# Two-layer trunk: gated recurrence, spatial gating and chunk-causal latent attention

A Trainium2 kernel in Tile, and a series of changes to it. Each change is traced through the code, then its result is given.

The kernel runs `DEPTH` = 2 layers over 1024 tokens of width 1024, worked on in eight tiles of 128 tokens. Operands are split into a high and a low F32R part, and `mm3` adds three products of the parts into PSUM. `Slots` and `bank` hand out long-lived SBUF and PSUM tiles while the code is traced, and `SM` hands out the 48 columns of the tile `ring` in turn. The recurrent branch comes as closures from `lru_steps` that wait in the list `pend` and are issued by `drain` between projections. The framework orders each read after the writes traced before it and each overwrite after the reads traced before it; `keep` additionally holds chosen instructions in program order.

## The inputs

The reference program's inputs, by name, type and shape:

~~~text
x: float32 [1, 1024, 1024]
positions: int32 [1, 1024]
pre_norm_g: float32 [2, 1024]
w_in: float32 [2, 1024, 2272]
conv_w: float32 [2, 4, 384]
conv_b: float32 [2, 384]
lru_wa: float32 [2, 6, 64, 64]
lru_ba: float32 [2, 384]
lru_wx: float32 [2, 6, 64, 64]
lru_bx: float32 [2, 384]
lru_lambda: float32 [2, 384]
q_norm_g: float32 [2, 192]
w_uq: float32 [2, 192, 576]
kv_norm_g: float32 [2, 128]
w_ukv: float32 [2, 128, 768]
sgu_norm_g: float32 [2, 256]
sgu_norm_b: float32 [2, 256]
sgu_w: float32 [2, 4, 128, 128]
sgu_b: float32 [2, 4, 128]
branch_norm_g: float32 [2, 1024]
w_out: float32 [2, 1024, 1024]
post_norm_g: float32 [2, 1024]
~~~

## The kernel

This version passes the check below. Parts that the changes do not touch are left out, as marked.

~~~python
import numpy as np
import concourse.bass as bass
import concourse.tile as tile
from concourse import mybir
from concourse.masks import make_identity
F32 = mybir.dt.float32
F32R = mybir.dt.float32r
BF16 = mybir.dt.bfloat16
I32 = mybir.dt.int32
AF = mybir.ActivationFunctionType
ALU = mybir.AluOpType
AX = mybir.AxisListType
T = 1024
D = 1024
NT = T // 128
DEPTH = 2
EPS = 1e-6
HEADS = 6
SCALE = float(np.float32(96.0) ** np.float32(-0.5))
C_XA, C_GA, C_LAT, C_GB, C_U, C_V, C_GC = 0, 384, 768, 1120, 1504, 1760, 2016
W_ROWS = (0, 128, 256, 768, 896, 384, 512, 640)
YA, YC, YB = 0, 3, 5
RSQ = -1.0 / 8192
TWO_PI = 2.0 * np.pi
EXP_C = (1.0, 0.5, 1.0 / 6, 1.0 / 24, 1.0 / 120, 1.0 / 720, 1.0 / 5040)
def _cut(value, lowest_bit):
    q = 2.0 ** lowest_bit
    return float(np.floor(value / q) * q)
NR, NF, NH = 33, 7, 3
W_ON_V = (C_U, C_GC)
Q_ON_V = ((0, 0), (0, 1), (1, 1), (4, 0))
Y_ON_V = (2, 4, 5, 6, 8, 9, 13, 14, 16, 19, 20, 21, 23)
WO_ON_V = (1, 4, 5)
EARLY = (20, 22)
class Slots:
    def __init__(self, pool, count, width, dt, name):
        self.free_list = [pool.tile([128, width], dt, name=f"{name}{i}") for i in range(count)]
        self.owner, self.retired = {}, []
    def take(self, shape):
        t = self.free_list.pop(0)
        if len(t.shape) == len(shape) == 3:
            self.owner[id(t)] = (t, t)
            return t
        n = 1
        for d in shape[1:]:
            n *= d
        v = t[:, 0:n]
        if len(shape) == 3:
            v = v.rearrange("p (a b) -> p a b", b=shape[2])
        elif len(shape) == 4:
            v = v.rearrange("p (a b c) -> p a b c", b=shape[2], c=shape[3])
        self.owner[id(v)] = (v, t)
        return v
    def give(self, v):
        t = self.owner.pop(id(v))[1]
        if not any(t is r for r in self.retired):
            self.free_list.append(t)
    def lend(self, t):
        self.retired = [r for r in self.retired if r is not t]
        self.free_list.append(t)
    def retire(self, t):
        self.retired.append(t)
        self.free_list = [r for r in self.free_list if r is not t]
    def idle(self, t):
        return not any(t is o for _, o in self.owner.values())
def trunk_kernel(tc, A, out):
    nc = tc.nc
    keep = tc.keep_in_program_order
    V, S_, G, PE = nc.vector, nc.scalar, nc.gpsimd, nc.tensor
    cst = tc.alloc_tile_pool(name="cst", bufs=1)
    dram = tc.alloc_tile_pool(name="dram", bufs=1, space=bass.MemoryType.DRAM)
    pps = tc.alloc_tile_pool(name="pps", bufs=1, space=bass.MemoryType.PSUM)
    banks = {"P2": [pps.tile([128, 1024], F32, name=f"pw{i}") for i in range(2)],
             "P1": [pps.tile([128, 512], F32, name=f"pa{i}") for i in range(4)]}
# ... lines 75 to 86 left out
    def bank(kind):
        turn[kind] = (turn[kind] + 1) % len(banks[kind])
        return banks[kind][turn[kind]]
    ring = cst.tile([128, 48, 8], F32, name="ring")
    ring_at = [0]
    def SM(n):
        ring_at[0] = (ring_at[0] + 1) % 48
        return ring[:, ring_at[0], 0:n]
    def mm3(ps, sh, sl, mh, ml, start, stop):
        PE.matmul(ps, lhsT=sh, rhs=mh, start=start, stop=False)
        PE.matmul(ps, lhsT=sh, rhs=ml, start=False, stop=False)
        PE.matmul(ps, lhsT=sl, rhs=mh, start=False, stop=stop)
    def rsqrt(ms, n, out=None):
        x, y, u = SM(n), SM(n), SM(n)
        V.tensor_scalar(out=x, in0=ms, scalar1=EPS, scalar2=None, op0=ALU.add)
        V.tensor_scalar(out=y.bitcast(I32), in0=x.bitcast(I32), scalar1=-0.5,
                        scalar2=float(0x5F3759DF), op0=ALU.mult, op1=ALU.add)
        for c in (3.0, 12.0, 768.0):
# ... lines 105 to 109 left out
            V.scalar_tensor_tensor(out=y, in0=u, scalar=c, in1=y, op0=ALU.subtract, op1=ALU.mult)
        if out is not None:
            V.tensor_scalar(out=out, in0=y, scalar1=RSQ, scalar2=None, op0=ALU.mult)
        return y
    ident = cst.tile([128, 128], F32, name="ident")
    make_identity(nc, ident)
    ones = cst.tile([128, 1], F32, name="ones")
    V.memset(ones, 1.0)
    mask_a = cst.tile([1, 128], BF16, name="mask_a")
    mask_b = cst.tile([1, 64], BF16, name="mask_b")
    V.memset(mask_a, 0.0)
    V.memset(mask_a[:, 0:64], 1.0)
    V.memset(mask_b, -1e30)
    Y = cst.tile([128, 8, T], F32, name="Y")
    MQ = cst.tile([128, T], F32, name="MQ")
    par = cst.tile([128, 80], F32, name="par")
    hb = cst.tile([128, 12], F32, name="hb")
    k2 = cst.tile([128, 6], F32, name="k2")
    m2k2 = cst.tile([128, 6], F32, name="m2k2")
    CK = cst.tile([128, NT, 16], F32, name="CK")
    SK = cst.tile([128, NT, 16], F32, name="SK")
    pg = cst.tile([128, DEPTH * 8], F32, name="pg")
    bst = cst.tile([128, NT, 6], F32, name="bst")
    mv = cst.tile([128, NT, 2], F32, name="mv")
    msa, msb, msc, ra, rc, rb = [cst.tile([128, NT], F32, name=s) for s in ("msa", "msb", "msc", "ra", "rc", "rb")]
    tails = cst.tile([128, 3, 4], F32, name="tails")
    rt = cst.tile([128, 2, 64], F32, name="rt")
    RS = Slots(cst, NR, 1024, F32R, "R")
    FS = Slots(cst, NF, 1024, F32, "F")
    HS = Slots(cst, NH, 512, F32, "H")
    YS = Slots(cst, 0, 1024, F32, "Y")
    yrow = [Y[:, r] for r in range(8)]
    yhalf = [Y[:, 2 * i:2 * i + 2, 0:512] for i in range(4)]
    x1_dram = dram.tile([T, D], F32, name="x1")
    def load_x(src, t):
        x = FS.take((128, 2, 512))
        nc.sync.dma_start(out=x, in_=src[t * 128:(t + 1) * 128, :].rearrange("p (a b) -> p a b", b=512))
        return x
    def load_bcast(src):
        g = FS.take((128, 2, 512))
        nc.sync.dma_start(out=g.rearrange("p a b -> p (a b)"), in_=src.partition_broadcast(128))
        V.tensor_scalar(out=g, in0=g, scalar1=RSQ, scalar2=None, op0=ALU.mult)
        return g
    def load_pre_gain():
        st = HS.take((128, 128))
        V.memset(st, 0.0)
        nc.sync.dma_start(out=st[0:DEPTH * 8, :], in_=A["pre_norm_g"].rearrange("l (k p) -> (l k) p", p=128))
        pp = bank("P1")
        PE.transpose(pp[:, 0:128], st, ident)
        V.tensor_copy(pg, pp[:, 0:DEPTH * 8])
        HS.give(st)
    def load_params():
        prow = HS.take((128, 128))
        V.memset(prow, 0.0)
        for r, n, src in (
            (0, 24, A["conv_w"].rearrange("l t (f p) -> (l t f) p", p=128)),
            (24, 6, A["conv_b"].rearrange("l (f p) -> (l f) p", p=128)),
            (30, 6, A["lru_ba"].rearrange("l (f p) -> (l f) p", p=128)),
            (36, 6, A["lru_bx"].rearrange("l (f p) -> (l f) p", p=128)),
            (42, 6, A["lru_lambda"].rearrange("l (f p) -> (l f) p", p=128)),
            (48, 16, A["branch_norm_g"].rearrange("l (f p) -> (l f) p", p=128)),
            (64, 8, A["sgu_b"].rearrange("l g p -> (l g) p")),
            (72, 2, A["q_norm_g"][:, 0:128]),
            (74, 2, A["kv_norm_g"]),
        ):
            nc.sync.dma_start(out=prow[r:r + n, :], in_=src)
        for d in (0, 64):
            nc.sync.dma_start(out=prow[76:78, d:d + 64], in_=A["q_norm_g"][:, 128:192])
        return prow
    def turn_params(prow):
        pp = bank("P1")
        keep(PE.transpose(pp[:, 0:128], prow, ident))
        keep(V.tensor_copy(par, pp[:, 0:80]))
        HS.give(prow)
    def softplus_consts():
        V.tensor_scalar(out=hb, in0=par[:, 30:42], scalar1=0.5, scalar2=None, op0=ALU.mult)
        lam = par[:, 42:48]
        n = 6
        ab, kf, r, p, e, z, w = [SM(n) for _ in range(7)]
        V.tensor_scalar(out=ab, in0=lam, scalar1=-1.0, scalar2=None, op0=ALU.mult)
        V.tensor_tensor(out=ab, in0=ab, in1=lam, op=ALU.min)
        V.tensor_scalar(out=ab, in0=ab, scalar1=-80.0, scalar2=None, op0=ALU.max)
        V.tensor_scalar(out=kf, in0=ab, scalar1=float(1 / np.log(2)), scalar2=None, op0=ALU.mult)
        V.tensor_scalar(out=kf, in0=kf, scalar1=12582912.0, scalar2=None, op0=ALU.add)
        V.tensor_scalar(out=kf, in0=kf, scalar1=-12582912.0, scalar2=None, op0=ALU.add)
        ln2h = _cut(np.log(2), -14)
        V.scalar_tensor_tensor(out=r, in0=kf, scalar=-ln2h, in1=ab, op0=ALU.mult, op1=ALU.add)
        V.scalar_tensor_tensor(out=r, in0=kf, scalar=-float(np.log(2) - ln2h), in1=r, op0=ALU.mult, op1=ALU.add)
        V.tensor_scalar(out=p, in0=r, scalar1=EXP_C[-1], scalar2=None, op0=ALU.mult)
        for c in EXP_C[-2::-1]:
            V.scalar_tensor_tensor(out=p, in0=p, scalar=c, in1=r, op0=ALU.add, op1=ALU.mult)
        V.tensor_scalar(out=p, in0=p, scalar1=1.0, scalar2=None, op0=ALU.add)
        V.tensor_scalar(out=kf, in0=kf, scalar1=127.0, scalar2=None, op0=ALU.add)
        V.tensor_scalar(out=e.bitcast(I32), in0=kf, scalar1=8388608.0, scalar2=None, op0=ALU.mult)
        V.tensor_tensor(out=e, in0=e, in1=p, op=ALU.mult)
        V.tensor_scalar(out=z, in0=e, scalar1=2.0, scalar2=None, op0=ALU.add)
        V.reciprocal(out=z, in_=z)
        V.tensor_tensor(out=z, in0=z, in1=e, op=ALU.mult)
        V.tensor_tensor(out=w, in0=z, in1=z, op=ALU.mult)
        V.tensor_scalar(out=p, in0=w, scalar1=1.0 / 17, scalar2=None, op0=ALU.mult)
        for c in (15, 13, 11, 9, 7, 5, 3):
            V.scalar_tensor_tensor(out=p, in0=p, scalar=1.0 / c, in1=w, op0=ALU.add, op1=ALU.mult)
        V.scalar_tensor_tensor(out=p, in0=p, scalar=1.0, in1=z, op0=ALU.add, op1=ALU.mult)
        V.tensor_scalar(out=k2, in0=lam, scalar1=-1.0, scalar2=0.0, op0=ALU.mult, op1=ALU.max)
        V.scalar_tensor_tensor(out=k2, in0=p, scalar=2.0, in1=k2, op0=ALU.mult, op1=ALU.add)
        V.tensor_scalar(out=k2, in0=k2, scalar1=2.0, scalar2=None, op0=ALU.mult)
        V.tensor_scalar(out=m2k2, in0=k2, scalar1=-2.0, scalar2=None, op0=ALU.mult)
    def rope_tables():
        pos_i = cst.tile([128, NT], I32, name="pos_i")
        nc.sync.dma_start(out=pos_i, in_=A["positions"].rearrange("b (t p) -> p (b t)", p=128),
                          allow_slow_non_contiguous=True)
        frow = cst.tile([128, 16], F32, name="frow")
        nc.sync.dma_start(out=frow, in_=A["inv_freq"].partition_broadcast(128))
        pos = SM(NT)
        keep(V.tensor_copy(pos, pos_i))
        W = FS.take((128, 8, NT * 16))
        ang, q1, q2, t2, r, s2 = [W[:, i].rearrange("p (t f) -> p t f", f=16) for i in range(6)]
# ... lines 227 to 235 left out
        def nearest(dst, src, k):
            V.tensor_scalar(out=dst, in0=src, scalar1=float(k), scalar2=None, op0=ALU.mult)
            V.tensor_scalar(out=dst, in0=dst, scalar1=12582912.0, scalar2=None, op0=ALU.add)
            V.tensor_scalar(out=dst, in0=dst, scalar1=-12582912.0, scalar2=None, op0=ALU.add)
        def axpy(dst, q, c, src):
            V.scalar_tensor_tensor(out=dst, in0=q, scalar=-c, in1=src, op0=ALU.mult, op1=ALU.add)
# ... lines 242 to 257 left out
        TQ = FS.take((128, NT, 128))
# ... lines 259 to 261 left out
        for h in range(2):
            ps = bank("PL")
            for t in range(4):
                PE.transpose(ps[:, t * 128:(t + 1) * 128], TQ[:, h * 4 + t, :], ident)
            V.tensor_copy(MQ[:, h * 512:(h + 1) * 512], ps)
        FS.give(TQ)
    def row_rsqrt(xs, cols=((0, 1024),), order=lambda i: i):
        n = len(xs) * len(cols)
        ms = SM(n)
        for i in range(n):
            q = HS.take((128, 512))
            c = slice(*cols[i // len(xs)])
            order(S_.activation(q.bitcast(BF16)[:, c], xs[i % len(xs)].rearrange("p a b -> p (a b)")[:, c],
                                AF.Square, scale=1.0 / 32, accum_out=ms[:, i:i + 1]))
            HS.give(q)
        if len(cols) > 1:
            V.scalar_tensor_tensor(out=ms[:, 0:1], in0=ms[:, 0:1], scalar=ms[:, 1:2], in1=ms[:, 2:3], op0=ALU.add,
                                   op1=ALU.add)
        return rsqrt(ms[:, 0:len(xs)], len(xs))
    def prenorm(xs, ns, order=lambda i: i, eng=None):
        r = row_rsqrt(xs, order=order)
        for i, (x, n) in enumerate(zip(xs, ns)):
            (eng or V).tensor_scalar(out=n, in0=x, scalar1=r[:, i:i + 1], scalar2=RSQ, op0=ALU.mult, op1=ALU.mult)
        return ns
    def turn_pair(l, xn, hT, pair, slots):
        half, o = pair // 2, (pair % 2) * 256
        for kk in range(4):
            ps = bank("P1")
            pv = ps.rearrange("p (k t) -> p k t", k=2)
            for j in range(2):
                for i in range(2):
                    PE.transpose(pv[:, j, i * 128:(i + 1) * 128],
                                 xn[i][:, kk // 2, (2 * (kk % 2) + j) * 128:(2 * (kk % 2) + j + 1) * 128], ident)
            h, lo = hT[half][kk]
            for j in range(2):
                hs = h[:, j, o:o + 256]
                g = pg[:, l * 8 + 2 * kk + j:l * 8 + 2 * kk + j + 1]
                S_.activation(hs, pv[:, j], AF.Copy, scale=g)
                V.scalar_tensor_tensor(out=lo[:, j, o:o + 256], in0=pv[:, j], scalar=g, in1=hs.bitcast(F32),
                                       op0=ALU.mult, op1=ALU.subtract)
        for x in xn:
            slots.give(x)
    def new_hT():
        return [(RS.take((128, 2, 512)), RS.take((128, 2, 512))) for _ in range(4)]
    def split(src, h, lo, eng=None):
        S_.activation(h, src, AF.Copy)
        (eng or G).tensor_tensor(out=lo, in0=src, in1=h.bitcast(F32), op=ALU.subtract)
    class W:
        def __init__(self, l, c0, n, per, now=True):
            self.n, self.per, self.parts, self.staged, self.eng = n, per, [], [], V if c0 in W_ON_V else G
            for q in range(8 // per):
                st = FS.take((128, per, n))
                nc.sync.dma_start(out=st, in_=A["w_in"][l, q * per * 128:(q + 1) * per * 128, c0:c0 + n]
                                  .rearrange("(k p) c -> p k c", p=128))
                self.staged.append(st)
                if now:
                    self.split()
        def split(self, order=lambda i: i):
            for st in self.staged:
                h, lo = RS.take((128, self.per, self.n)), RS.take((128, self.per, self.n))
                order(S_.activation(h, st, AF.Copy))
                self.eng.tensor_tensor(out=lo, in0=st, in1=h.bitcast(F32), op=ALU.subtract)
                FS.give(st)
                self.parts.append((h, lo))
            self.staged = []
        def __call__(self, k):
            h, lo = self.parts[k // self.per]
            return h[:, k % self.per], lo[:, k % self.per]
        def give(self):
            for p in self.parts:
                for t in p:
                    RS.give(t)
    def feat(ps, hT, w, m, half, ts=slice(0, 512)):
        for k in range(8):
            wh, wl = w(k)
            hh, hl = hT[half][k // 2]
            mm3(ps[:, ts], wh[:, m * 128:(m + 1) * 128], wl[:, m * 128:(m + 1) * 128], hh[:, k % 2, ts],
                hl[:, k % 2, ts], k == 0, k == 7)
    def toks(hT, w, t, n, kind="P1"):
        ps = bank(kind)
        for k in range(8):
            wh, wl = w(k)
            hh, hl = hT[t // 4][k // 2]
            o = (t % 4) * 128
            mm3(ps[:, 0:n], hh[:, k % 2, o:o + 128], hl[:, k % 2, o:o + 128], wh, wl, k == 0, k == 7)
        return ps
    def gate_in(ps, yf, half):
        th = HS.take((128, 512))
        S_.activation(th, ps, AF.Tanh, scale=0.5)
        yv = Y[:, yf, half * 512:(half + 1) * 512]
        V.scalar_tensor_tensor(out=yv, in0=th, scalar=1.0, in1=ps, op0=ALU.add, op1=ALU.mult)
        HS.give(th)
    def load_gates(l):
        st = FS.take((128, 2, 3, 128))
        V.memset(st, 0.0)
        for g, name in enumerate(("lru_wa", "lru_wx")):
            for hh in range(2):
                nc.sync.dma_start(out=st[hh * 64:(hh + 1) * 64, g, :, hh * 64:(hh + 1) * 64],
                                  in_=A[name][l].rearrange("(f e) i j -> e i f j", e=2)[hh])
        h, lo = RS.take((128, 2, 3, 128)), RS.take((128, 2, 3, 128))
        keep(S_.activation(h, st, AF.Copy))
        keep(V.tensor_tensor(out=lo, in0=st, in1=h.bitcast(F32), op=ALU.subtract))
        FS.give(st)
        return h, lo
    def conv(l, f, half, ps, xc):
        c0 = half * 512
        def w(j):
            return par[:, l * 12 + j * 3 + f:l * 12 + j * 3 + f + 1]
        S_.activation(xc[:, c0:c0 + 512], ps, AF.Identity, scale=w(3), bias=par[:, 24 + l * 3 + f:25 + l * 3 + f])
        if half == 0:
            V.tensor_copy(tails[:, f, 0:3], ps[:, 509:512])
        for s in (1, 2, 3):
            o = xc[:, c0 + s:c0 + 512]
            V.scalar_tensor_tensor(out=o, in0=ps[:, 0:512 - s], scalar=w(3 - s), in1=o, op0=ALU.mult, op1=ALU.add)
            if half == 1:
# ... lines 377 to 379 left out
    def lru_steps(l, f, xc, gw):
        c = l * 3 + f
        st = {}
        def parts():
            st["h"], st["l"] = RS.take((128, 1024)), RS.take((128, 1024))
            split(xc, st["h"], st["l"], V)
        def gates(half):
            hs = slice(half * 512, (half + 1) * 512)
            for g in range(2):
                if half == 0:
                    st["t%d" % g] = FS.take((128, 1024))
                ps = bank("PG")
                mm3(ps, gw[0][:, g, f], gw[1][:, g, f], st["h"][:, hs], st["l"][:, hs], True, True)
                S_.activation(st["t%d" % g][:, hs], ps, AF.Tanh, scale=0.5, bias=hb[:, g * 6 + c:g * 6 + c + 1])
            if half == 1:
                RS.give(st["h"])
                RS.give(st["l"])
        def e1():
            st["v"], st["a"] = FS.take((128, 1024)), FS.take((128, 1024))
            S_.activation(st["v"], st["t0"], AF.Tanh, scale=k2[:, c:c + 1], bias=k2[:, c:c + 1])
            S_.activation(st["a"], st["t0"], AF.Exp, scale=m2k2[:, c:c + 1], bias=m2k2[:, c:c + 1])
        def e2():
            a, v, e = st["a"], st["v"], st["t0"]
            V.tensor_scalar(out=a, in0=a, scalar1=1.0, scalar2=None, op0=ALU.add)
            V.scalar_tensor_tensor(out=e, in0=v, scalar=1.0, in1=a, op0=ALU.add, op1=ALU.mult)
        def e3():
            a, v, e = st["a"], st["v"], st["t0"]
            V.scalar_tensor_tensor(out=e, in0=e, scalar=4.0, in1=a, op0=ALU.subtract, op1=ALU.mult)
            V.tensor_scalar(out=a, in0=e, scalar1=-0.5, scalar2=-1.0, op0=ALU.mult, op1=ALU.add)
            S_.activation(v, v, AF.Sqrt)
        def e4():
            e, v, gx = st["t0"], st["v"], st["t1"]
            V.tensor_tensor(out=e, in0=e, in1=v, op=ALU.mult)
            V.scalar_tensor_tensor(out=gx, in0=gx, scalar=1.0, in1=xc, op0=ALU.add, op1=ALU.mult)
            FS.give(v)
            FS.give(xc)
        def e5():
            e, gx = st["t0"], st["t1"]
            V.scalar_tensor_tensor(out=e, in0=e, scalar=-0.25, in1=gx, op0=ALU.mult, op1=ALU.mult)
            V.tensor_tensor_scan(out=gx, data0=st["a"], data1=e, initial=0.0, op0=ALU.mult, op1=ALU.add)
            FS.give(e)
            FS.give(st["a"])
        def e6():
            V.scalar_tensor_tensor(out=Y[:, YA + f, :], in0=st["t1"], scalar=0.5, in1=Y[:, YA + f, :],
                                   op0=ALU.mult, op1=ALU.mult)
            FS.give(st["t1"])
        return [parts, lambda: gates(0), lambda: gates(1), e1, e2, e3, e4, e5, e6]
    pend = []
    def drain(n=1):
        for _ in range(n):
            if pend:
                pend.pop(0)()
    def stats(f0, n, ms, t0, width, eng, kind):
        sq = []
        for j in range(n):
# ... lines 435 to 437 left out
            if j:
                eng.tensor_tensor(out=sq[0], in0=sq[0], in1=q, op=ALU.add)
                HS.give(q)
        ps = bank(kind)
        for i in range(4):
            PE.matmul(ps[:, i:i + 1], lhsT=sq[0][:, i * 128:(i + 1) * 128], rhs=ones,
                      start=True, stop=True)
        HS.give(sq[0])
        V.tensor_scalar(out=ms, in0=ps[:, 0:4],
# ... lines 447 to 449 left out
    load_pre_gain()
    xn = [load_x(A["x"][0], t) for t in range(2)]
    ws = {0: W(0, 0, 256, 4)}
    xn += [load_x(A["x"][0], t) for t in range(2, 4)]
    hT = [new_hT()]
    x4 = [load_x(A["x"][0], t) for t in range(4, NT)]
    ws[1] = W(0, 256, 256, 4, now=False)
    prow = load_params()
    prenorm(xn[:2], xn[:2])
    turn_pair(0, xn[:2], hT, 0, FS)
    prenorm(xn[2:], xn[2:])
    for p in range(2):
        prenorm(x4[2 * p:2 * p + 2], x4[2 * p:2 * p + 2], keep, G)
    turn_pair(0, xn[2:], hT, 1, FS)
    ws[1].split(keep)
    turn_params(prow)
    xn, xs = x4, FS
    for l in range(DEPTH):
        xc, last, gw = {}, [], []
        def group(g, half):
            pss = [bank("PF") for m in range(2)]
            if g == 0:
                for p in range(2):
                    for m in range(2):
                        feat(pss[m], hT, ws[g], m, half, slice(p * 256, (p + 1) * 256))
            for m in range(2):
                f = 2 * g + m
                ps = pss[m]
                if g:
                    feat(ps, hT, ws[g], m, half)
                if f < 3:
                    if half == 0:
                        xc[f] = FS.take((128, 1024))
                    conv(l, f, half, ps, xc[f])
                    if half == 1:
                        steps = lru_steps(l, f, xc[f], gw)
                        pend.extend(steps[:-1])
                        last.append(steps[-1])
                else:
                    gate_in(ps, YA + f - 3, half)
                drain(3)
            if half == 1:
                ws[g].give()
        group(0, 0)
        hT.append(new_hT())
        for p in range(2):
            turn_pair(l, xn[2 * p:2 * p + 2], hT, 2 + p, xs)
        if l:
            for r in yrow[3:]:
                FS.lend(r)
        else:
            for r in yrow[:3]:
                FS.retire(r)
        if l:
            ws[1] = W(l, 256, 256, 4)
        gw.extend(load_gates(l))
        ws[2] = W(l, 512, 256, 4, now=False)
        ws[2].split(*([keep] if l == 0 else []))
        group(1, 0)
        if l == 0:
            softplus_consts()
        group(0, 1)
        group(1, 1)
        w = W(l, C_U, 512, 2)
        group(2, 0)
        group(2, 1)
        pend.extend(last)
        pend.append(lambda: [RS.give(t) for t in gw])
        for r in yrow[3:5]:
            FS.retire(r)
        vg, ug, gg = [], [], []
        def bgain(j):
            return par[:, 48 + l * 8 + j:49 + l * 8 + j]
        sg = HS.take((128, 2, 256))
        nc.sync.dma_start(out=sg[:, 0], in_=A["sgu_norm_g"][l].partition_broadcast(128))
        nc.sync.dma_start(out=sg[:, 1], in_=A["sgu_norm_b"][l].partition_broadcast(128))
        vparts = {}
        def sgu_norm(half):
            r = rsqrt(mv[:, half * 4:half * 4 + 4, 1], 4)
            for i in range(4):
                t = half * 4 + i
                V.tensor_scalar(out=vg[half][:, i], in0=vg[half][:, i], scalar1=mv[:, t, 0:1], scalar2=r[:, i:i + 1],
                                op0=ALU.subtract, op1=ALU.mult)
        def sgu_affine(half):
            V.scalar_tensor_tensor(out=vg[half], in0=vg[half], scalar=RSQ, in1=sg[:, 0:1].to_broadcast([128, 4, 256]),
                                   op0=ALU.mult, op1=ALU.mult)
            V.tensor_tensor(out=vg[half], in0=vg[half], in1=sg[:, 1:2].to_broadcast([128, 4, 256]), op=ALU.add)
            vparts[half] = RS.take((128, 4, 256)), RS.take((128, 4, 256))
            split(vg[half], *vparts[half], G)
            FS.give(vg[half])
        def sgu_mix(half):
            h, lo = vparts[half]
            for g in range(4):
                cs = slice(g * 64, (g + 1) * 64)
                ps = bank("PG")[:, 0:256]
                mm3(ps, swh[:, g * 128:(g + 1) * 128], swl[:, g * 128:(g + 1) * 128], h[:, :, cs], lo[:, :, cs],
                    True, True)
                uv = ug[half][:, :, cs]
                V.scalar_tensor_tensor(out=uv, in0=ps.rearrange("p (n c) -> p n c", c=64),
                                       scalar=par[:, 64 + l * 4 + g:65 + l * 4 + g], in1=uv,
                                       op0=ALU.add, op1=ALU.mult)
            RS.give(h)
            RS.give(lo)
        wgc = W(l, C_GC, 256, 4)
        for t in range(NT):
            if t % 4 == 0:
                vg.append(FS.take((128, 4, 256)))
                ug.append(FS.take((128, 4, 256)))
            ps = toks(hT, w, t, 512, "P8")
            v = vg[t // 4][:, t % 4]
            S_.activation(v, ps[:, 256:512], AF.Gelu_apprx_tanh)
# ... lines 561 to 563 left out
            if t == 3:
                pend.extend([lambda: sgu_norm(0), lambda: sgu_affine(0)])
            drain(2)
        w.give()
# ... lines 568 to 572 left out
        for g in range(4):
            PE.transpose(swp[:, g * 128:(g + 1) * 128], sw[:, g], ident)
        HS.give(sw)
        swt = RS.take((128, 2, 512))
        swh, swl = swt[:, 0], swt[:, 1]
        split(swp[:, 0:512], swh, swl, V)
        if l == 0:
            rope_tables()
        pend.extend([lambda: sgu_norm(1), lambda: sgu_affine(1), lambda: sgu_mix(0), lambda: sgu_mix(1)])
        w, wl = wgc, W(l, C_LAT, 352, 2)
        for t in range(NT):
            if t % 4 == 0:
                gg.append(FS.take((128, 4, 256)))
            ps = toks(hT, w, t, 256, "PK")
            th = HS.take((128, 256))
            S_.activation(th, ps[:, 0:256], AF.Tanh, scale=0.5)
# ... lines 589 to 596 left out
        def sgu_gate(half):
            V.scalar_tensor_tensor(out=ug[half], in0=ug[half], scalar=0.5, in1=gg[half], op0=ALU.mult, op1=ALU.mult)
            for i in range(4):
                S_.activation(gg[half][:, i], ug[half][:, i], AF.Square, scale=1.0 / 16,
                              accum_out=msc[:, half * 4 + i:half * 4 + i + 1])
            FS.give(gg[half])
        def ratios():
            rsqrt(msa, NT, ra)
            rsqrt(msc, NT, rc)
            q = SM(NT)
            V.scalar_tensor_tensor(out=q, in0=msa, scalar=EPS, in1=ra, op0=ALU.add, op1=ALU.mult)
            V.tensor_tensor(out=rc, in0=q, in1=rc, op=ALU.mult)
        def gain_a():
            for j in range(3):
                V.tensor_scalar(out=Y[:, YA + j], in0=Y[:, YA + j], scalar1=bgain(j), scalar2=None, op0=ALU.mult)
        def sgu_out(half):
            assert all(FS.idle(r) for r in yrow[3:5])
            for i in range(4):
                t = half * 4 + i
                V.tensor_scalar(out=ug[half][:, i], in0=ug[half][:, i], scalar1=rc[:, t:t + 1], scalar2=None,
                                op0=ALU.mult)
            for j in range(2):
                ps = bank("PM")[:, 0:512]
                for i in range(4):
                    PE.transpose(ps[:, i * 128:(i + 1) * 128], ug[half][:, i, j * 128:(j + 1) * 128], ident)
                S_.activation(Y[:, YC + j, half * 512:(half + 1) * 512], ps, AF.Copy, scale=bgain(6 + j))
            FS.give(ug[half])
# ... lines 624 to 678 left out
        def load_uq(r0, n, gcol):
# ... lines 680 to 684 left out
            for o, i, c in ((96, 80, 16), (112, 64, 16), (0, 0, 96)):
                V.tensor_scalar(out=st[:, :, o:o + c], in0=st[:, :, i:i + c], scalar1=g, scalar2=RSQ, op0=ALU.mult,
                                op1=ALU.mult)
            i = len(uq)
# ... lines 689 to 699 left out
        nc.sync.dma_start(out=st, in_=A["w_ukv"][l])
        V.tensor_scalar(out=st, in0=st, scalar1=par[:, 74 + l:75 + l], scalar2=RSQ, op0=ALU.mult, op1=ALU.mult)
        ukh, ukl = RS.take((128, 2, 6, 64)), RS.take((128, 2, 6, 64))
        sv = st.rearrange("p (h s c) -> p s h c", s=2, c=64)
        for s in range(2):
            split(sv[:, s], ukh[:, s], ukl[:, s], V)
        FS.give(st)
        vs, vt, qs, kbs = {}, [], {}, {0: kb}
        def values(t):
            ps = bank("P1")
            ts = slice(t * 128, (t + 1) * 128)
            mm3(ps[:, 0:384], kvh[:, ts], kvl[:, ts], ukh[:, 1].rearrange("p h c -> p (h c)"),
                ukl[:, 1].rearrange("p h c -> p (h c)"), True, True)
            if t % 2 == 0:
                vs["a", t // 2] = RS.take((128, 2, 4, 128))
# ... lines 715 to 723 left out
        def more_keys(p):
            kb = kbs.setdefault(p, [])
            while len(kb) < 2:
                kb.append((RS.take((128, 1024)), RS.take((128, 1024))))
                for i in range(2):
                    S_.activation(kb[-1][i][64:128], kb0[i][64:128].bitcast(F32), AF.Copy)
        def keys(p):
            kb = kbs[p % 2]
            for half in range(2):
# ... lines 733 to 735 left out
                wl = ukl[:, 0, 2 * p:2 * p + 2].rearrange("p h c -> p (h c)")
                mm3(ps, wh, wl, kvh[:, hs], kvl[:, hs], True, True)
                for e in range(2):
                    src = ps[e * 64:(e + 1) * 64]
                    kh, kl = kb[e]
                    S_.activation(kh[0:64, hs], src, AF.Copy)
                    V.tensor_tensor(out=kl[0:64, hs], in0=src, in1=kh[0:64, hs].bitcast(F32), op=ALU.subtract)
            if p == 2:
                for t in (ukh, ukl, kvh, kvl):
                    RS.give(t)
        def drop_keys(p):
            for e in kbs[p]:
                for t in e:
                    RS.give(t)
        def queries(h, half):
            hs = slice(half * 512, (half + 1) * 512)
            ps = bank("PU" if not vt else "PT")
            mm3(ps, uq[0][h], uq[1][h], qh0[:, hs], ql0[:, hs], True, False)
            PE.matmul(ps, lhsT=uq[2][h], rhs=q1[:, hs], start=False, stop=False)
            PE.matmul(ps, lhsT=uq[3][h], rhs=q1[:, hs], start=False, stop=True)
            qm = HS.take((128, 512))
            V.tensor_tensor(out=qm, in0=ps, in1=MQ[:, hs], op=ALU.mult)
            q = RS.take((128, 2, 512))
            split(qm, q[:, 0], q[:, 1], V if (h, half) in Q_ON_V else G)
            HS.give(qm)
            qs[h, half] = q
            if (h, half) == (HEADS - 1, 1):
                for t in (*uqs, qh0, ql0, q1):
                    RS.give(t)
        probs = {}
        def scores(h, j):
            kh, kl = kbs[h // 2 % 2][h % 2]
            q = qs[h, j // 2]
            if j < 2:
                pair = FS.take((128, 2, 512))
                pw = bank("P2")
            else:
                pair = None
            res = []
            for i in (2 * j, 2 * j + 1):
                n = (i + 1) * 128
                o = (i % 4) * 128
                sh, sl = q[:, 0, o:o + 128], q[:, 1, o:o + 128]
                ps = bank("P2") if j >= 2 else pw[:, (i % 2) * 512:(i % 2 + 1) * 512]
                step = n // 2 if n == 640 else 512
                for c0 in range(0, n, step):
                    w = max(256, min(step, n - c0))
                    diag = c0 <= i * 128 < c0 + step
                    o0 = c0 // step * 512
                    mm3(ps[:, o0:o0 + w], sh, sl, kh[:, c0:c0 + w], kl[:, c0:c0 + w], True, not diag)
                    if diag:
                        d0 = o0 + i * 128 - c0 + 64
                        PE.matmul(ps[:, d0:d0 + 64], lhsT=mask_a, rhs=mask_b, start=False, stop=True)
                if step < 512:
                    sv = ps.rearrange("p (a b) -> p a b", b=512)[:, :, 0:step]
                else:
                    sv = ps[:, 0:n].rearrange("p (a b) -> p a b", a=1)
                mx, sm, rs = SM(1), SM(1), SM(1)
                V.tensor_reduce(out=mx, in_=sv, axis=AX.XY, op=ALU.max, negate=True)
                p = FS.take((128, 1024)) if j >= 2 else pair[:, i % 2]
                S_.activation(p[:, 0:n].rearrange("p (a b) -> p a b", a=sv.shape[1]), sv, AF.Exp, bias=mx, accum_out=sm)
                V.reciprocal(out=rs, in_=sm)
                G.tensor_scalar(out=p[:, 0:n], in0=p[:, 0:n], scalar1=rs, scalar2=1.0, op0=ALU.mult, op1=ALU.mult)
                res.append(p)
            probs[h, j] = res, [pair] if j < 2 else res
            if j % 2 == 1:
                RS.give(q)
            if j == 3 and h in (3, 5):
                drop_keys(h // 2 % 2)
        def mixv(h, j):
            p, held = probs.pop((h, j))
            nb = 2 * j + 2
            o = bank("PO")
            for b0 in range(0, nb, 2):
                ps = bank("PT")
                pv = ps.rearrange("p (b q) -> p b q", b=2)
                end = b0 == nb - 2
                for c, b in ((0, b0 + 1), (1, b0)):
                    for i in range(2):
                        if not (end and c == 0 and i == 0):
                            PE.transpose(pv[:, c, i * 128:(i + 1) * 128], p[i][:, b * 128:(b + 1) * 128], ident)
                pt = RS.take((128, 2, 512))
                c0 = 128 if end else 0
                if end:
                    G.memset(pt[:, :, 0:128].bitcast(F32), 0.0)
                split(ps[:, c0:512], pt[:, 0, c0:512], pt[:, 1, c0:512], V)
                for c, b in ((1, b0), (0, b0 + 1)):
                    sv = vt[b][h]
                    for part in range(2):
                        PE.matmul(o, lhsT=sv, rhs=pt[:, part, c * 256:(c + 1) * 256],
                                  start=(b == 0 and part == 0), stop=(b == nb - 1 and part == 1))
                RS.give(pt)
            for t in held:
# ... lines 829 to 839 left out
        def tile_cols(t):
            return ((0, 512), (512, 768), (768, 1024)) if t == NT - 1 else ((0, 1024),)
        def project(t, a, b, bufs=None):
            ts = slice(t * 128, (t + 1) * 128)
            yh, yl, z = bufs or (RS.take((128, 8, 128)), RS.take((128, 8, 128)), FS.take((128, 2, 512)))
            split(Y[:, a:b, ts], yh[:, a:b], yl[:, a:b], G)
            ps = bank("P2")
            zf = z.rearrange("p a b -> p (a b)")
            for c0, c1 in tile_cols(t):
                c = slice(c0, c1)
                for k in range(a, b):
                    for d in range(c0, c1, 512):
                        cs = slice(d, min(d + 512, c1))
                        mm3(ps[:, cs], yh[:, k], yl[:, k], wo[k][0][:, cs], wo[k][1][:, cs], k == a, k == b - 1)
                if a == 0:
                    S_.activation(zf[:, c], ps[:, c], AF.Copy, scale=ra[:, t:t + 1])
# ... lines 856 to 859 left out
        def load_wo():
# ... lines 861 to 864 left out
            h, lo = RS.take((128, 1024)), RS.take((128, 1024))
            eng = V if k in WO_ON_V else G
            if k < 5:
                split(st, h, lo, eng)
            elif eng is V:
                S_.activation(h, st, AF.Copy, scale=bgain(r // 128))
                V.scalar_tensor_tensor(out=lo, in0=st, scalar=bgain(r // 128), in1=h.bitcast(F32), op0=ALU.mult,
# ... lines 872 to 878 left out
        def prepare(n):
            if n < len(units):
                h, j = units[n]
                if j == 0 and h % 2 == 0:
                    keys(h // 2)
                if j % 2 == 0:
                    queries(h, j // 2)
# ... lines 886 to 984 left out
def kernel(x, positions, pre_norm_g, w_in, conv_w, conv_b, lru_wa, lru_ba, lru_wx, lru_bx, lru_lambda, q_norm_g, w_uq,
# ... lines 986 to 992 left out
    A = {k: nc.dram_tensor(f"in_{k}", v.shape, mybir.dt.from_np(v.dtype), kind="ExternalInput").ap()
         for k, v in arrays.items()}
    out = nc.dram_tensor("out_y", arrays["x"].shape, F32, kind="ExternalOutput").ap()
# ... lines 996 to 1000 left out
~~~

## The check

Each version is built for the chip and then run in the instruction-level simulator with its race detector on. The run must end, and the outputs must be finite and agree with the reference within bounds. A version can fail by a data race (a PSUM bank conflict among them), a semaphore race, a deadlock, NaN or inf, wrong values, a read of memory that it has not written, or a refusal by the build. The simulator fills memory that was never written with NaN and refuses most reads of bytes that still belong to an earlier tile. Tile gives a tile its slot at its first write; tiles of one tag take their slots in the order in which the code first writes them, while other ready work may be reordered; a deadlock over slots is found when the kernel is built.

## Change 1, to the kernel above

~~~diff
--- before.py
+++ after.py
@@ -182,11 +182,10 @@
         keep(V.tensor_copy(par, pp[:, 0:80]))
         HS.give(prow)
     def softplus_consts():
-        V.tensor_scalar(out=hb, in0=par[:, 30:42], scalar1=0.5, scalar2=None, op0=ALU.mult)
         lam = par[:, 42:48]
         n = 6
         ab, kf, r, p, e, z, w = [SM(n) for _ in range(7)]
-        V.tensor_scalar(out=ab, in0=lam, scalar1=-1.0, scalar2=None, op0=ALU.mult)
+        keep(V.tensor_scalar(out=ab, in0=lam, scalar1=-1.0, scalar2=None, op0=ALU.mult))
         V.tensor_tensor(out=ab, in0=ab, in1=lam, op=ALU.min)
         V.tensor_scalar(out=ab, in0=ab, scalar1=-80.0, scalar2=None, op0=ALU.max)
         V.tensor_scalar(out=kf, in0=ab, scalar1=float(1 / np.log(2)), scalar2=None, op0=ALU.mult)
@@ -488,6 +487,8 @@
                 else:
                     gate_in(ps, YA + f - 3, half)
                 drain(3)
+                if l == 0 and (g, half, m) == (0, 1, 0):
+                    softplus_consts()
             if half == 1:
                 ws[g].give()
         group(0, 0)
@@ -507,7 +508,7 @@
         ws[2].split(*([keep] if l == 0 else []))
         group(1, 0)
         if l == 0:
-            softplus_consts()
+            V.tensor_scalar(out=hb, in0=par[:, 30:42], scalar1=0.5, scalar2=None, op0=ALU.mult)
         group(0, 1)
         group(1, 1)
         w = W(l, C_U, 512, 2)
~~~

The change leaves only the `hb` write before `group(0, 1)`, moves the rest of `softplus_consts()` into that group after m = 0's `drain(3)`, and wraps its first instruction in `keep`. Two things are to be checked: whether every `e1` is issued after `k2` and `m2k2` are written, and whether every `gates` call drained before `softplus_consts()` reads only constants already written.

`pend` is empty until `group(0, 1)`, since `group(0, 0)` and `group(1, 0)` have half 0. There m = 0 adds `parts`, two `gates` and `e1` to `e5`; its `drain(3)` pops the first three. `softplus_consts()` then writes `k2` in three instructions and `m2k2` in its last. m = 1's `drain(3)` pops `e1`, whose two activations read both tiles behind those writes. Each tile has six columns and `c = l * 3 + f` ends at 5, so one call serves both layers.

The kept negation reads `par`, filled by the earlier kept copy in `turn_params`, and writes a column of `ring`, which `prenorm` has already written. It needs nothing from a later kept instruction.

`gates(0)` and `gates(1)` of f = 0 read `gw`, the parts of `xc`, and `hb` columns 0 and 6. `gw.extend(load_gates(l))` stands before `group(1, 0)`, `parts` is popped first, and the line that writes all twelve columns of `hb` stands before `group(0, 1)`. Neither `gates` call touches `k2` or `m2k2`.

Verdict: it passes the check.

Result: the version passed the check.

## Change 2, on top of change 1

~~~diff
--- before.py
+++ after.py
@@ -148,7 +148,6 @@
     def load_bcast(src):
         g = FS.take((128, 2, 512))
         nc.sync.dma_start(out=g.rearrange("p a b -> p (a b)"), in_=src.partition_broadcast(128))
-        V.tensor_scalar(out=g, in0=g, scalar1=RSQ, scalar2=None, op0=ALU.mult)
         return g
     def load_pre_gain():
         st = HS.take((128, 128))
@@ -280,9 +279,9 @@
     def prenorm(xs, ns, order=lambda i: i, eng=None):
         r = row_rsqrt(xs, order=order)
         for i, (x, n) in enumerate(zip(xs, ns)):
-            (eng or V).tensor_scalar(out=n, in0=x, scalar1=r[:, i:i + 1], scalar2=RSQ, op0=ALU.mult, op1=ALU.mult)
+            (eng or V).tensor_scalar(out=n, in0=x, scalar1=r[:, i:i + 1], scalar2=None, op0=ALU.mult)
         return ns
-    def turn_pair(l, xn, hT, pair, slots):
+    def turn_pair(l, xn, hT, pair, slots, order=lambda i: i):
         half, o = pair // 2, (pair % 2) * 256
         for kk in range(4):
             ps = bank("P1")
~~~

The change drops the multiplication by `RSQ` from `load_bcast` and from `prenorm`, and gives `turn_pair` an `order` parameter that its shown body does not use. Two things are to be checked: whether the gain from `load_bcast` still has the scale that its consumers expect, and whether the `y` that `rsqrt` returns to `prenorm` is brought to true scale before `hT` is used.

In the version it starts from, `load_bcast` returns the gain times `RSQ`, which is -1/8192. After the change it returns the raw gain, larger by a factor of -8192. The only other edits are the one in `prenorm` and a parameter that is never used, so nothing in the diff takes that factor up again.

`rsqrt` writes `y` times `RSQ` into `out` when one is given, but returns `y` itself, which is -8192 times the true value. `row_rsqrt` passes no `out`, so `prenorm` receives the raw `y`, and its new line computes only x times `r[:, i:i + 1]`. `turn_pair` transposes that and applies `AF.Copy, scale=g`; `g` is a column of `pg`, copied from the transposed `pre_norm_g` without `RSQ`.

So `hT` holds -8192 times the normalised input, and `feat` carries the factor into PSUM. `gate_in` then takes `AF.Tanh` of half that product and multiplies by the product itself. The tanh saturates with the wrong sign, so no later linear factor can cancel it. This error enters first in the data flow; the raw gain is a second one. The outputs disagree with the reference.

Verdict: it gives wrong values.

Result: the version gave wrong values.

~~~text
output 0 (1, 1024, 1024): relative error 6.698e+03 (under 2e-2 is asked for); farthest at (0, 121, 618): 58888.01953125 for 0.07972818613052368
~~~

## Change 3, on top of change 1

~~~diff
--- before.py
+++ after.py
@@ -185,7 +185,7 @@
         lam = par[:, 42:48]
         n = 6
         ab, kf, r, p, e, z, w = [SM(n) for _ in range(7)]
-        keep(V.tensor_scalar(out=ab, in0=lam, scalar1=-1.0, scalar2=None, op0=ALU.mult))
+        V.tensor_scalar(out=ab, in0=lam, scalar1=-1.0, scalar2=None, op0=ALU.mult)
         V.tensor_tensor(out=ab, in0=ab, in1=lam, op=ALU.min)
         V.tensor_scalar(out=ab, in0=ab, scalar1=-80.0, scalar2=None, op0=ALU.max)
         V.tensor_scalar(out=kf, in0=ab, scalar1=float(1 / np.log(2)), scalar2=None, op0=ALU.mult)
~~~

The change removes the `keep` wrapper from the first instruction of `softplus_consts()`, leaving the call where it stands in `group(0, 1)`. Two things are to be checked: whether tracked dependencies alone order the writes of `k2` and `m2k2` before the reads in `e1`, and whether the `ring` columns from `SM` stay correct and the build free of deadlock wherever the scheduler places that instruction.

In the version it starts from, `softplus_consts()` is traced between m = 0's and m = 1's `drain(3)` in `group(0, 1)`. It writes `k2` three times and then `m2k2`, each from `par` or from values traced earlier in the call. m = 1's `drain(3)` pops the first `e1`, which reads both as scale and bias, so each read carries a read-after-write dependency. Inside the call one Vector instruction reads what the one before wrote; the Trainium skill's VectorE page says that the drain between them does not make such a read safe and that a semaphore does, and the tracked dependency supplies it. None of this came from `keep`.

`SM` picks a column when the code is traced, whatever the schedule. The call takes seven consecutive columns of 48, so `ab` to `w` are distinct, and a column's next holder writes it only behind the reads traced before.

The negation's input `par` comes from `turn_params`, and `ring` has had its slot since `prenorm` wrote it. The instruction opens no tile. Removing `keep` adds no new order between instructions, and the remaining dependencies run from earlier to later traced instructions, so no circle can close.

Verdict: it passes the check.

Result: the version passed the check.

## Change 4, to the kernel above

~~~diff
--- before.py
+++ after.py
@@ -186,7 +186,7 @@
         lam = par[:, 42:48]
         n = 6
         ab, kf, r, p, e, z, w = [SM(n) for _ in range(7)]
-        V.tensor_scalar(out=ab, in0=lam, scalar1=-1.0, scalar2=None, op0=ALU.mult)
+        keep(V.tensor_scalar(out=ab, in0=lam, scalar1=-1.0, scalar2=None, op0=ALU.mult))
         V.tensor_tensor(out=ab, in0=ab, in1=lam, op=ALU.min)
         V.tensor_scalar(out=ab, in0=ab, scalar1=-80.0, scalar2=None, op0=ALU.max)
         V.tensor_scalar(out=kf, in0=ab, scalar1=float(1 / np.log(2)), scalar2=None, op0=ALU.mult)
~~~

The change wraps the second instruction of `softplus_consts()`, the negation of `lam` into `ab`, in `keep`, and leaves the call before `group(0, 1)`. Two things are to be checked: whether that instruction's place among the other kept instructions lets each get its inputs and slots without waiting on a later one, and whether `hb`, `k2` and `m2k2` are still written before `gates` and `e1` read them.

On layer 0 the printed kept instructions ahead of the negation are four squares in `prenorm` over `x4`, two activations of `ws[1].split(keep)`, two in `turn_params`, two in `load_gates` and two of `ws[2].split`. The negation reads `par[:, 42:48]`, written by the kept copy in `turn_params`, and writes one column of `ring`, which `prenorm` has already written and which therefore holds its slot. The next printed kept instruction is the copy of `pos` in `rope_tables`, traced after `group(2, 1)`. The negation reads nothing from it, and program order agrees with every dependency, so no kept instruction waits on a later one.

`hb` is written by the call's first line, which is unkept and needs only `par`. The call stands before `group(0, 1)`. There m = 0 puts eight steps into the empty `pend`, and its `drain(3)` issues `parts`, `gates(0)` and `gates(1)`; m = 1's `drain(3)` issues `e1`. The writes of `hb`, `k2` and `m2k2` are all traced before these reads, and the tracked dependencies order them.

Verdict: it passes the check.

Result: the version passed the check.

## Change 5, on top of change 1

~~~diff
--- before.py
+++ after.py
@@ -773,6 +773,7 @@
             else:
                 pair = None
             res = []
+            sm, rs = SM(2), SM(2)
             for i in (2 * j, 2 * j + 1):
                 n = (i + 1) * 128
                 o = (i % 4) * 128
@@ -781,23 +782,23 @@
                 step = n // 2 if n == 640 else 512
                 for c0 in range(0, n, step):
                     w = max(256, min(step, n - c0))
-                    diag = c0 <= i * 128 < c0 + step
                     o0 = c0 // step * 512
-                    mm3(ps[:, o0:o0 + w], sh, sl, kh[:, c0:c0 + w], kl[:, c0:c0 + w], True, not diag)
-                    if diag:
-                        d0 = o0 + i * 128 - c0 + 64
-                        PE.matmul(ps[:, d0:d0 + 64], lhsT=mask_a, rhs=mask_b, start=False, stop=True)
+                    mm3(ps[:, o0:o0 + w], sh, sl, kh[:, c0:c0 + w], kl[:, c0:c0 + w], True, True)
                 if step < 512:
                     sv = ps.rearrange("p (a b) -> p a b", b=512)[:, :, 0:step]
                 else:
                     sv = ps[:, 0:n].rearrange("p (a b) -> p a b", a=1)
-                mx, sm, rs = SM(1), SM(1), SM(1)
+                mx = SM(1)
                 V.tensor_reduce(out=mx, in_=sv, axis=AX.XY, op=ALU.max, negate=True)
                 p = FS.take((128, 1024)) if j >= 2 else pair[:, i % 2]
-                S_.activation(p[:, 0:n].rearrange("p (a b) -> p a b", a=sv.shape[1]), sv, AF.Exp, bias=mx, accum_out=sm)
-                V.reciprocal(out=rs, in_=sm)
-                G.tensor_scalar(out=p[:, 0:n], in0=p[:, 0:n], scalar1=rs, scalar2=1.0, op0=ALU.mult, op1=ALU.mult)
+                S_.activation(p[:, 0:n].rearrange("p (a b) -> p a b", a=sv.shape[1]), sv, AF.Exp, bias=mx,
+                              accum_out=sm[:, i % 2:i % 2 + 1])
                 res.append(p)
+            V.reciprocal(out=rs, in_=sm)
+            for i, p in enumerate(res):
+                n = (2 * j + i + 1) * 128
+                G.tensor_scalar(out=p[:, 0:n], in0=p[:, 0:n], scalar1=rs[:, i:i + 1], scalar2=1.0, op0=ALU.mult,
+                                op1=ALU.mult)
             probs[h, j] = res, [pair] if j < 2 else res
             if j % 2 == 1:
                 RS.give(q)
~~~

The change removes the `mask_a`/`mask_b` matmul from `scores`, closes every `mm3` group itself, and normalises both query tiles after the loop from two-column `sm` and `rs`. Two things are to be checked: whether each `sm` and `rs` column belongs to the tile it scales and is written before `V.reciprocal`, and whether the diagonal scores still exclude what the reference excludes.

The loop runs `i` over 2j and 2j + 1, and `accum_out=sm[:, i % 2:i % 2 + 1]` gives the first tile column 0 and the second column 1. `V.reciprocal(out=rs, in_=sm)` is traced after both activations. The second loop counts 0 and 1, scales `res[i]` by `rs[:, i:i + 1]`, and takes n = (2j + i + 1) * 128, the width that was exponentiated. Each sum belongs to its tile.

`mask_a` holds 1 in columns 0 to 63 and 0 in 64 to 127, and `mask_b` is 64 values of -1e30. In the version it starts from, their product was added at `d0 = o0 + i * 128 - c0 + 64`, which pushed keys i * 128 + 64 to i * 128 + 127 out of reach for the first 64 queries of tile i.

After the change that matmul is gone. For tile 0, queries 0 to 63 take their maximum and sum over keys 0 to 127, and `mixv` transposes that diagonal block and multiplies it by the values. In all eight tiles 64 queries attend to 64 keys that the reference excludes, so the outputs are wrong.

Verdict: it gives wrong values.

Result: the version gave wrong values.

~~~text
output 0 (1, 1024, 1024): relative error 1.614e-01 (under 2e-2 is asked for); farthest at (0, 4, 682): -2.4957292079925537 for 1.7432115077972412
~~~
